# A change to a kernel

A Trainium2 kernel in raw Bass. Each change is traced through the code before it is run; then its result is given, and at the end why.

## The inputs

From the reference program:

~~~python
D_MODEL = 1024
BATCH = 1
SEQ = 256
DEPTH = 2
CHUNK = 64
N_EVEN = (DEPTH + 1) // 2
N_ODD = DEPTH // 2
POOL_WINDOWS = (2, 4, 8, 16)
N_POOL_GROUPS = 4
POOL_WIDTH = D_MODEL // 2
POOL_GROUP = POOL_WIDTH // N_POOL_GROUPS
SB_HEAD_DIM = 64
SB_HEADS = (D_MODEL // 2) // SB_HEAD_DIM
SB_WIDTH = SB_HEADS * SB_HEAD_DIM
SB_BLOCK = 128
IN_WIDTH = POOL_WIDTH + 3 * SB_WIDTH
MIX_WIDTH = POOL_WIDTH + SB_WIDTH
RW_HEAD = 64
RW_HEADS = D_MODEL // RW_HEAD
W_LORA = 64
A_LORA = 64
G_LORA = 160
GN_EPS = 64e-5
N_EXPERTS = 64
TOP_K = 8
N_GROUPS = 8
TOPK_GROUPS = 4
EXPERT_FF = 256
SHARED_FF = 256
ROUTED_SCALE = 2.5
MOE_BLOCK = 128
DN_ALPHA = (2.0 * DEPTH) ** 0.25
DN_BETA = (8.0 * DEPTH) ** -0.25
LN_EPS = 1e-5
kernel_name = 'hybrid_pool_stickbreak_rwkv7_moe'
~~~

The reference program's inputs, by name, type and shape:

~~~text
x: float32 [1, 256, 1024]
ln_mix_g: float32 [2, 1024]
ln_mix_b: float32 [2, 1024]
ln_ffn_g: float32 [2, 1024]
ln_ffn_b: float32 [2, 1024]
ab_w_in: float32 [1, 1024, 2048]
ab_pool_w: float32 [1, 4, 128, 128]
ab_pool_scale: float32 [1, 512]
ab_w_out: float32 [1, 1024, 1024]
rw_mu: float32 [1, 6, 1024]
rw_w_r: float32 [1, 1024, 1024]
rw_w_k: float32 [1, 1024, 1024]
rw_w_v: float32 [1, 1024, 1024]
rw_w_w1: float32 [1, 1024, 64]
rw_w_w2: float32 [1, 64, 1024]
rw_w0: float32 [1, 1024]
rw_a1: float32 [1, 1024, 64]
rw_a2: float32 [1, 64, 1024]
rw_a0: float32 [1, 1024]
rw_g1: float32 [1, 1024, 160]
rw_g2: float32 [1, 160, 1024]
rw_k_k: float32 [1, 1024]
rw_k_a: float32 [1, 1024]
rw_r_k: float32 [1, 16, 64]
rw_lnx_g: float32 [1, 1024]
rw_lnx_b: float32 [1, 1024]
rw_w_o: float32 [1, 1024, 1024]
moe_w_router: float32 [2, 1024, 64]
moe_e_bias: float32 [2, 64]
moe_w_gate: float32 [2, 64, 1024, 256]
moe_w_up: float32 [2, 64, 1024, 256]
moe_w_down: float32 [2, 64, 256, 1024]
moe_ws_gate: float32 [2, 1024, 256]
moe_ws_up: float32 [2, 1024, 256]
moe_ws_down: float32 [2, 256, 1024]
~~~

## The kernel

This version passes the check below. Parts that the changes do not touch are left out, as marked.

~~~python
import math
from contextlib import ExitStack
import numpy as np
import concourse.bass as bass
from concourse import mybir
P = 128
D = 1024
T = 256
TT = T // P
KT = D // P
E = 64
FF = 256
# ... lines 13 to 20 left out
PAIRS = E // 2
QUADS = E // 4
H0 = 8
HD = 64
CH = 64
# ... lines 26 to 32 left out
CB = 256
# ... lines 34 to 40 left out
ds = bass.ds
class Link:
    def __init__(self, eng, sem):
        self.eng, self.sem, self.base, self.n = eng, sem, 0, 0
# ... lines 45 to 47 left out
    def sync(self):
        self.eng.wait_ge(self.sem, self.base + self.n)
# ... lines 50 to 55 left out
def program(nc, a):
    ctx = ExitStack()
    with ctx:
        def sb(name, shape, dt=F32):
            return ctx.enter_context(nc.sbuf_tensor(name, shape, dt))
        def sem(name):
            return ctx.enter_context(nc.semaphore(name))
# ... lines 63 to 65 left out
        RING = sb("RING", [P, 3, 6144])
# ... lines 67 to 72 left out
        before = sb("before", [P, P])
        bones = sb("bones", [P, P])
# ... lines 75 to 80 left out
        m01 = sb("m01", [P, T])
        MU = sb("MU", [P, 6, KT])
        VEC = sb("VEC", [P, 8, KT])
        V_W0, V_A0, V_KK, V_KA, V_RK, V_LG, V_LB, V_1KA = range(8)
# ... lines 85 to 94 left out
        PS = ctx.enter_context(nc.psum_tensor("PS", [P, 8, 512], F32))
# ... lines 96 to 112 left out
        flat = RING[:, :, :].rearrange("p s f -> p (s f)")
# ... lines 114 to 170 left out
        WB = ax(2, 2048)
# ... lines 172 to 174 left out
        UQK = a0_(12, T)
# ... lines 176 to 188 left out
        PSC = a0b(4)
# ... lines 190 to 194 left out
        KTT = a1_(KT, T)
        SG = a1_(KT, T)
        AT = a1_(KT, T)
        RT = a1_(KT, T)
        assert a1_.at == 12288
        SGRT = AR[:, mix0:12288].rearrange("p (n k t) -> p n k t", n=4, k=KT)[:, 1::2]
        V1 = a1_(TT, D)
        GTT = a1_(KT, T)
        XX = a1_(KT, T)
        YTK = XX.rearrange("p k t -> p (k t)").rearrange("p (t d) -> p t d", t=TT)
        BONT = a1_(TT, 16)
# ... lines 206 to 209 left out
        DCE = a1_(NCH, KT)
        l1x = a1_.at
        XM = a1_(2, KT, T)
        LH = a1_(4, T)
        g2b = a1_(D)
        a1s = Area(flat, 12288, 18432)
# ... lines 216 to 227 stand in the diff
        area_b = Area(flat, 6144, 18432)
        def take(*shape):
            n = int(np.prod(shape))
            return (area_a if area_a.at + n <= area_a.end else area_b)(*shape)
        half_rows = [slice(0, CH), slice(CH, P)]
        R1 = take(2, KT, CH)
        LB = R1.rearrange("p n k t -> p (n k t)")
        LG = take(D)
        DG = [take(KT, CH) for _ in range(2)]
        XI = [take(KT, CH) for _ in range(2)]
# ... lines 238 to 240 left out
        GMB = [take(KT, 2, CH) for _ in range(NCH)]
        GMK = [take(KT, 2, CH) for _ in range(NCH)]
        UU = AT.rearrange("p k t -> p (k t)").rearrange("p (c k t) -> p c k t", c=NCH, k=KT)
        SS = KTT.rearrange("p k t -> p (k t)").rearrange("p (c k t) -> p c k t", c=NCH, k=KT)
        RES = xT[:, :, :].rearrange("p k t -> p (k t)").rearrange("p (t d) -> p t d", t=TT)
        WO = [WB[:, 0, :], WB[:, 1, :], SG.rearrange("p k t -> p (k t)"), RT.rearrange("p k t -> p (k t)")]
# ... lines 247 to 257 left out
        s_wl = [sem(f"mixer_chunk_loaded{b}") for b in range(2)]
        s_wo = [sem(f"mixer0_out{c}_loaded") for c in range(2, 4)]
        s_pj = sem("projection_done")
        s_pe = sem("projection_copied")
# ... lines 262 to 323 left out
        def load_chunk(sp, src, b, c):
            sp.dma_start(chunk(b), src[:, :, ds(c * CB, CB)]).then_inc(s_wl[b], 16)
# ... lines 326 to 333 left out
        def swapped(x):
            return x.rearrange("p (t a r) -> p t a r", t=TT, a=2)[:, :, ::-1, :]
        def project_heads(pe, x, base, chunks, tile0, x_whole=None):
            with pe.Fori(0, chunks // 2) as i:
                for b in range(2):
                    pe.wait_ge(s_wl[b], 16 * i + 16 * (base // 2 + 1))
                    for c in range(2):
                        pe.wait_ge(s_pe, 4 * i + (tile0 + 2 * b + c + 1))
                        for k in range(KT):
                            if k == KT // 2 and b == 0 and c == 0 and x_whole:
                                x_whole()
                            for h in range(2):
                                rhs = swapped(x[:, k, :]) if h else x[:, k, :]
                                ins = nc.tensor.matmul(PS[half_rows[h], 4 + 2 * b + c, 0:T],
                                                       chunk(b)[:, k, c * P + h * HD:c * P + (h + 1) * HD],
                                                       rhs, start=(k == 0), stop=(k == KT - 1))
                        ins.then_inc(s_pj, 1)
        def project_channels(pe, x, base, chunks, tile0, x_whole=None):
# ... lines 352 to 362 left out
        def project_tokens(pe, x, base, chunks, tile0, by_head=False):
            with pe.Fori(0, chunks // 2) as i:
                for b in range(2):
                    pe.wait_ge(s_wl[b], 16 * i + 16 * (base // 2 + 1))
                    for t in range(TT):
                        pe.wait_ge(s_pe, 4 * i + (tile0 + 2 * b + t + 1))
                        if by_head:
                            for h in range(2):
                                heads_of = lambda m: m.rearrange("p (j h d) -> p j h d", h=2, d=HD)[:, :, h, :]
                                for k in range(KT):
                                    for q in range(2):
                                        n = t * P + (q ^ h) * CH
                                        ins = nc.tensor.matmul(heads_of(PS[half_rows[q], 4 + 2 * b + t, 0:CB]),
                                                               x[:, k, n:n + CH], heads_of(chunk(b)[:, k, :]),
                                                               start=(k == 0), stop=(k == KT - 1))
                        else:
                            for k in range(KT):
                                ins = nc.tensor.matmul(PS[:, 4 + 2 * b + t, 0:CB], x[:, k, t * P:(t + 1) * P],
                                                       chunk(b)[:, k, :], start=(k == 0), stop=(k == KT - 1))
                        ins.then_inc(s_pj, 1)
# ... lines 383 to 391 left out
        def copy_tiles(s, dst, tile0, iters):
            with s.Fori(0, iters) as i:
                for n in range(4):
                    s.wait_ge(s_pj, 4 * i + (tile0 + n + 1))
                    nc.scalar.copy(dst[:, ds(4 * i + n, 1), :], PS[:, 4 + n:5 + n, 0:T]).then_inc(s_pe, 1)
# ... lines 397 to 504 left out
        def gp_mix0(g):
# ... lines 506 to 508 left out
            src, w = UQK[:, 0:4, :], 1
            for lv, dst in enumerate([WS1, WS2, WS1, WS2]):
# ... lines 511 to 516 left out
                src, w = dst, 2 * w
# ... lines 518 to 573 left out
        def act_mix0(s):
            s.sem_inc(s_pe, 4)
# ... lines 576 to 579 left out
            def turned(q):
# ... lines 581 to 589 left out
            nc.scalar.activation(FFT[:, :, 0:T], ZM[:, :, :], ACT.Sigmoid, scale=-1.0).then_inc(s_sig, 1)
            nc.scalar.activation(BET[:, :, :], ZM[:, :, :], ACT.Sigmoid).then_inc(s_sig, 1)
            for n in range(4):
                s.wait_ge(s_pj, 12 + n + 1)
                nc.scalar.copy(V0[:, n % 2, (n // 2) * CB:(n // 2) * CB + CB], PS[:, 4 + n, 0:CB]).then_inc(s_pe, 1)
            s.wait_ge(s_zm, 8)
            s.wait_ge(s_w, 1)
            nc.scalar.activation(FFT[:, :, 0:T], ZM[:, :, :], ACT.Sigmoid, scale=-1.0).then_inc(s_sig, 1)
            turned(0)
            nc.scalar.activation(BET[:, :, :], ZM[:, :, :], ACT.Sigmoid).then_inc(s_sig, 1)
            s.wait_ge(s_yp, 1)
            for g in range(4):
                nc.scalar.activation(CAT[:, g, :], PS[:, 4 + g // 2, (g % 2) * T:(g % 2) * T + T], ACT.Copy,
                                     scale=PSC[:, g:g + 1]).then_inc(s_cat, 1)
# ... lines 604 to 607 left out
        def dve_mix0(v, link):
# ... lines 609 to 611 left out
            nc.vector.reciprocal(ICN[:, :, :], ICN[:, :, :]).then_inc(s_l0c, 1)
            for q in range(TT):
# ... lines 614 to 616 left out
                for n in range(4):
                    nc.vector.scalar_tensor_tensor(
                        out=ZM[:, 2 * n:2 * n + 2, :], in0=PS[:, 4 * q + n, :].rearrange("p (h k) -> p h k", h=2),
                        scalar=HD ** -0.5, in1=MQ[:, q:q + 1, :].to_broadcast([P, 2, T]),
                        op0=ALU.mult, op1=ALU.add).then_inc(s_zm, 1)
                v.wait_ge(s_sig, 2 * q + 1)
                fl = lambda m: m.rearrange("p h k -> p (h k)")[:, ::-1]
                link(nc.vector.tensor_tensor_scan(out=fl(IPR), data0=fl(FFT), data1=fl(Z1), initial=1.0,
                                                  op0=ALU.mult, op1=ALU.add))
                link.sync()
                v.wait_ge(s_sig, 2 * q + 2)
                nc.vector.tensor_tensor(BET[:, :, :], BET[:, :, :], IPR[:, :, 1:T + 1], ALU.mult).then_inc(s_w, 1)
        s_lw = sem("lora_weights_loaded")
# ... lines 630 to 689 stand in the diff
            V = nc.vector
            flat2 = lambda m: m.rearrange("p k t -> p (k t)")
            copy_turned(v, nc.vector.tensor_copy, 2, 2)
            v.wait_ge(s_xT, 12)
            v.wait_ge(s_vec, 16 * 10)
# ... lines 695 to 701 stand in the diff
            for h in range(2):
                ks = slice(4 * h, 4 * h + 4)
                link(V.tensor_tensor(XX[:, ks, 1:T], xT[:, ks, 0:T - 1], xT[:, ks, 1:T], ALU.subtract))
                link(V.tensor_scalar(XX[:, ks, 0:1], xT[:, ks, 0:1], -1.0, None, ALU.mult))
# ... lines 706 to 740 stand in the diff
                                      PS[:, n, :], ALU.mult)
                if n < 3:
                    link(ins)
            ins.then_inc(r["key_norm_used"], 1)
            v.wait_ge(r["key_norm_used"], 1)
            link.sync()
            v.wait_ge(r["decays_ready"], 1)
            link(V.tensor_tensor(flat2(SG), flat2(T1), flat2(SG), ALU.mult))
            link(V.tensor_tensor(flat2(AT), flat2(AT), flat2(T1), ALU.mult))
            ends = T2[:, :, CH - 1::CH].rearrange("p k (t a) -> p t a k", t=TT)
            by_tile = DCE[:, :, :].rearrange("p (t a) k -> p t a k", t=TT)
            link(V.tensor_copy(by_tile[half_rows[0], :, :, :], ends[half_rows[0], :, :, :]))
            for par in range(2):
# ... lines 754 to 759 stand in the diff
                                             in1=RT[:, k, :], op0=ALU.mult, op1=ALU.mult)
            ins.then_inc(r["bonus_terms_ready"], 1)
            v.wait_ge(r["bonus_terms_ready"], 1)
            link(V.tensor_tensor(flat2(RT), flat2(RT), flat2(T2), ALU.mult))
            link(V.tensor_tensor(flat2(KTT), flat2(KTT), flat2(T3), ALU.mult))
            link.sync()
            v.sem_inc(r["operands_ready"], 1)
            v.wait_ge(s_pj, PROJECTED)
            v.wait_ge(r["bonus_done"], 1)
            dve_core(v, link)
        def dve_core(v, link):
            V = nc.vector
            wide = lambda m, n: m.rearrange("p (h o) -> p h o", o=1).to_broadcast([P, n, CH])
            bank = lambda b: PS[:, b, :].rearrange("p (k t) -> p k t", k=KT)
            mask = MKC[:, :, :].rearrange("p (o m) t -> p o (m t)", o=1).to_broadcast([P, 4, P])
            def masked(c, m, part, b):
                v.wait_ge(r["gram_done"], 4 * c + 2 * m + part + 1)
                dst = (GMB, GMK)[m][c][:, 4 * part:4 * part + 4, :, :].rearrange("p k m t -> p k (m t)")
                V.tensor_tensor(dst, PS[:, b, :].rearrange("p (k f) -> p k f", k=4), mask,
                                ALU.mult).then_inc(r["gram_masked"], 1)
            def factor(c, lv):
                w = c % 2
                v.wait_ge(r[f"product_done{w}"], (LEVELS + 1) * (c // 2) + lv + 1)
                dst, ready = (XI[w], r[f"factor_ready{w}"]) if lv else (DG[w], r[f"first_ready{w}"])
                V.tensor_tensor(dst, bank(4 * w), SM[:, lv:lv + 1, :].to_broadcast([P, KT, CH]),
                                ALU.mult).then_inc(ready, 1)
            def solution(c):
                v.wait_ge(r["solution_done"], c + 1)
                V.tensor_scalar(UU[:, c, :, :], bank(3), -1.0, None, ALU.mult).then_inc(r["solution_ready"], 1)
            def state(c):
                v.wait_ge(r["increment_done"], c + 1)
                dst, decay = SS[:, c + 1, :, :], wide(DCE[:, c, :], KT)
                if c == 0:
                    V.tensor_tensor(dst, bank(6), decay, ALU.mult).then_inc(r["state_ready"], 1)
                else:
                    link(V.tensor_tensor(dst, bank(6), SS[:, c, :, :], ALU.add))
                    link.sync()
                    V.tensor_tensor(dst, dst, decay, ALU.mult).then_inc(r["state_ready"], 1)
# ... lines 798 to 801 left out
            def normed(t):
# ... lines 803 to 806 left out
                V.tensor_scalar(RS[:, t, :], MVS[:, t, :, 1], GN_EPS, None, ALU.add).then_inc(r["variance_ready"], 1)
# ... lines 808 to 812 left out
                for part in range(2):
# ... lines 814 to 825 left out
                    V.tensor_tensor(y, y, RES[:, t, 512 * part:512 * part + 512],
                                    ALU.add).then_inc(r["normed_ready"], 1)
            def gated(t):
                for c in range(2):
                    v.wait_ge(r["result_turned"], 2 * t + c + 1)
                    n = t * P + c * CH
                    V.tensor_tensor(KTT[:, :, n:n + CH], bank(4 + 2 * t + c), GTT[:, :, n:n + CH],
                                    ALU.mult).then_inc(r["result_ready"], 1)
# ... lines 834 to 875 left out
            gated(0)
            stats(1)
            normed(1)
            gated(1)
        def act_mix1(s):
# ... lines 881 to 917 stand in the diff
            A = nc.scalar
            bank = lambda b: PS[:, b, :].rearrange("p (k t) -> p k t", k=KT)
            def turned(n):
                s.wait_ge(r["turned"], n + 1)
                t, m, part = n // 4, n % 4 // 2, n % 2
                A.copy((BTK, KTK)[m][t][:, 4 * part:4 * part + 4, :],
                       PS[:, (2, 3, 6, 7)[n % 4], :].rearrange("p (k t) -> p k t", k=4)).then_inc(r["turned_copied"], 1)
            def inverse(c, lv):
                w, wave = c % 2, c // 2
                if lv < LEVELS:
                    s.wait_ge(r[f"inverse_done{w}"], (LEVELS - 1) * wave + lv)
                    A.copy(DG[w], bank(4 * w)).then_inc(r[f"inverse_ready{w}"], 1)
                s.wait_ge(r[f"turned_inverse_done{w}"], LEVELS * wave + lv)
                A.copy(DT[c], bank(4 * w + 1)).then_inc(r[f"turned_inverse_ready{w}"], 1)
            def rhs(c):
                s.wait_ge(r["rhs_done"], c + 1)
                A.copy(R1[:, c % 2, :, :], bank(2)).then_inc(r["rhs_ready"], 1)
            def y_out(c):
                s.wait_ge(r["y_done"], c + 1)
                for h in range(2):
                    rows = token_rows(h, c)
# ... lines 939 to 941 left out
            def deviation(t):
                s.wait_ge(r["variance_ready"], t + 1)
                A.activation(RS[:, t, :], RS[:, t, :], ACT.Sqrt).then_inc(r["deviation_ready"], 1)
            def scale(t):
# ... lines 946 to 978 left out
            A.activation(UU[:, NCH - 1, :, :], bank(3), ACT.Copy, scale=-1.0).then_inc(r["solution_ready"], 1)
# ... lines 980 to 984 left out
        def gp_mix1(g):
            G = nc.gpsimd
            link = L[0]
            flat2 = lambda m: m.rearrange("p k t -> p (k t)")
            g.wait_ge(s_ln, 2 * TT)
            link(G.memset(OWN, 1.0))
            link(G.memset(WIN, 0.0))
            link.sync()
            for pattern, base, mult in (([[1, D]], 0, -HD), ([[-1, D]], HD - 1, HD)):
                link(G.affine_select(out=OWN, in_=OWN, compare_op=ALU.is_ge, fill=0.0, base=base, pattern=pattern,
                                     channel_multiplier=mult))
                link.sync()
# ... lines 997 to 1009 stand in the diff
                                     V1[:, t, :].rearrange("p (h d) -> p h d", h=16),
                                     BONT[:, t, :].rearrange("p (h o) -> p h o", o=1).to_broadcast([P, 16, HD]),
                                     ALU.mult))
                link.sync()
                G.tensor_tensor(RES[:, t, :], RES[:, t, :], LB, ALU.add).then_inc(r["residual_ready"], 1)
# ... lines 1015 to 1018 left out
        def unit(g, c):
            g.wait_ge(r["gram_masked"], 4 * c + 2)
            low = GMB[c][:, :, 0, :]
            nc.gpsimd.tensor_tensor(low, low, E64[:, :].rearrange("p (o t) -> p o t", o=1).to_broadcast([P, KT, CH]),
                                    ALU.add).then_inc(r["unit_ready"], 1)
        def seed(g, c):
            g.wait_ge(r["unit_ready"], c + 1)
            nc.gpsimd.tensor_tensor(DT[c], GMB[c][:, :, 0, :],
                                    SMT[:, :].rearrange("p (o t) -> p o t", o=1).to_broadcast([P, KT, CH]),
# ... lines 1028 to 1090 stand in the diff
            pe_core(pe)
        def pe_core(pe):
            mm = nc.tensor.matmul
            col = lambda k: slice(k * CH, (k + 1) * CH)
            values = lambda k, h, c: V1[token_rows(h, c), c // 2, k * P + h * HD:k * P + (h + 1) * HD]
            def grams(c, m, part, b):
                n = 4 * c + 2 * m + part
                if n >= 8:
                    pe.wait_ge(r["gram_masked"], {8: 3, 9: 4, 10: 7, 11: 8}.get(n, n - 3))
                for k, h in core[8 * part:8 * part + 8]:
                    cols = token_cols(h, c)
                    ins = mm(PS[token_rows(h, c), b, (k % 4) * P:(k % 4) * P + P], (AT, KTT)[m][half_rows[h], k, cols],
                             SGRT[half_rows[h], :, k, cols], start=True, stop=True)
                ins.then_inc(r["gram_done"], 1)
            def product(c, lv):
                w, wave = c % 2, c // 2
                if lv == 0:
                    pe.wait_ge(r["unit_ready"], c + 1)
# ... lines 1109 to 1112 left out
                for k, h in core:
                    rows = token_rows(h, c)
# ... lines 1115 to 1117 left out
            def inverse(c, lv):
# ... lines 1119 to 1124 left out
                if lv < LEVELS:
                    for k, h in core:
                        rows = token_rows(h, c)
                        ins = mm(PS[rows, 4 * w, col(k)], DT[c][rows, k, :], XI[w][rows, k, :], start=True, stop=True)
                    ins.then_inc(r[f"inverse_done{w}"], 1)
                for k, h in core:
                    rows = token_rows(h, c)
                    ins = mm(PS[rows, 4 * w + 1, col(k)], XI[w][rows, k, :], DT[c][rows, k, :], start=True, stop=True)
                ins.then_inc(r[f"turned_inverse_done{w}"], 1)
            def turn(n):
                t, m, part, b = n // 4, n % 4 // 2, n % 2, (2, 3, 6, 7)[n % 4]
                if n < 4:
                    pe.wait_ge(r["gram_masked"], 13 + n)
                else:
                    pe.wait_ge(r["turned_copied"], n - 3)
# ... lines 1140 to 1142 left out
                ins.then_inc(r["turned"], 1)
            def rhs_values(c):
# ... lines 1145 to 1148 left out
                for k, h in core:
                    rows = token_rows(h, c)
                    ins = mm(PS[rows, 2, col(k)], GMK[c][rows, k, 0, :], values(k, h, c), start=(k == 0), stop=(c == 0),
                             skip_group_check=True)
                ins.then_inc(r["rhs_begun"] if c else r["rhs_done"], 1)
            def rhs_state(c):
                pe.wait_ge(r["rhs_begun"], c)
                pe.wait_ge(r["state_ready"], c)
                for k, h in core:
                    rows = token_rows(h, c)
# ... lines 1159 to 1161 left out
            def solve(c):
# ... lines 1163 to 1167 left out
                for k, h in core:
                    rows = token_rows(h, c)
                    ins = mm(PS[rows, 3, col(k)], DT[c][rows, k, :], R1[rows, c % 2, k, :], start=True, stop=True)
                ins.then_inc(r["solution_done"], 1)
            def grow_values(c):
                if c:
                    pe.wait_ge(r["state_ready"], c)
                for k, h in core:
                    rows = token_rows(h, c)
                    mm(PS[half_rows[h], 6, col(k)], KTK[c // 2][rows, k, h * HD:(h + 1) * HD], values(k, h, c),
                       start=(k == 0), stop=False, skip_group_check=True)
            def grow_solution(c):
                pe.wait_ge(r["solution_ready"], c + 1)
                for k, h in core:
                    rows = token_rows(h, c)
# ... lines 1183 to 1185 left out
            def result_state(c):
# ... lines 1187 to 1190 left out
                ins.then_inc(r["y_begun"], 1)
            def result(c):
                if c % 2:
                    pe.wait_ge(r["y_begun"], c)
                for k, h in core:
                    rows = token_rows(h, c)
                    mm(PS[rows, 7, col(k)], GMK[c][rows, k, 1, :], values(k, h, c), start=(c == 0 and k == 0), stop=False,
                       skip_group_check=True)
                pe.wait_ge(r["solution_ready"], c + 1)
                for k, h in core:
                    rows = token_rows(h, c)
                    ins = mm(PS[rows, 7, col(k)], GMB[c][rows, k, 1, :], UU[rows, c, k, :], start=False, stop=True,
                             skip_group_check=True)
                ins.then_inc(r["y_done"], 1)
            def turn_result(t):
                for part in range(2):
                    pe.wait_ge(r["normed_ready"], 2 * t + part + 1)
                    for c in range(2):
                        for k, h in core[8 * part:8 * part + 8]:
                            rows = token_rows(h, c)
                            ins = mm(PS[half_rows[h], 4 + 2 * t + c, col(k)],
                                     YTK[rows, t, k * P + h * HD:k * P + (h + 1) * HD], ident[rows, rows],
                                     start=True, stop=True)
# ... lines 1214 to 1223 stand in the diff
            product(0, 0)
            product(1, 0)
            grams(2, 0, 0, 2)
            grams(2, 0, 1, 3)
            product(0, 1)
            product(1, 1)
# ... lines 1230 to 1311 left out
            pe.wait_ge(r["result_ready"], 4)
# ... lines 1313 to 1324 left out
        def moe_view(l):
# ... lines 1326 to 1343 left out
            def prefetch(sp):
# ... lines 1345 to 1350 left out
            def loads(sp):
# ... lines 1352 to 1358 left out
                with sp.Fori(1, PAIRS // 2) as i:
                    for half in range(2):
                        sp.wait_ge(q["gate_up_done"], 2 * i + (half - 1) + past["gate_up_done"])
                        for s in range(2):
                            load_gate_up(sp, 4 * i + 2 * half + s, 2 * half + s)
# ... lines 1364 to 1369 stand in the diff
                    sp.wait_ge(q["over_list"], 1)
                    rounds = nc.sync.value_load(cnti[0:1, 2 * l + 1:2 * l + 2], min_val=1, max_val=NOV // 2)
                    with sp.Fori(0, rounds) as i:
                        sp.wait_ge(q["over_free"], i + 1)
                        for s in range(2):
                            e = nc.sync.value_load(elist[0:1, ds(2 * i + s, 1)], min_val=0, max_val=E - 1)
# ... lines 1376 to 1432 left out
            def shared_down(pe, t, h, opens):
                for f in range(FT):
                    ins = nc.tensor.matmul(PS[:, 2 * t + h, :], HS[:, f, t * P:(t + 1) * P],
                                           wslot(-1)[2][:, f, h * 512:(h + 1) * 512], start=(opens and f == 0), stop=True,
                                           skip_group_check=True)
# ... lines 1438 to 1851 left out
        moe = [moe_view(l) for l in range(2)]
# ... lines 1853 to 1918 left out
~~~

## The check

Each version is built for the chip and then run in the instruction-level simulator with its race detector on. The run must end, and the outputs must be finite and agree with the reference within bounds. A version can fail by a data race, a semaphore race, a deadlock, NaN or inf, wrong values, a read of memory that it has not written, or a refusal by the build. The simulator fills memory that was never written with NaN and refuses most reads of bytes that still belong to an earlier tile. The race detector takes semaphore waits and drains, with what follows from them, as order. Queue order serves between TensorE's matmuls and transposes, except in the row-tile case below; on another engine it does not order a compute instruction's write after an earlier compute instruction's read, whatever the distance. It also counts as data races, when nothing orders them, two engines on one PSUM bank and 32-partition quadrant, reads included; two matmuls from different row tiles of one tiling mode into one bank and quadrant; and two Pool instructions in which different Q7 cores both read or both write the same 16 partitions, the cores being counted from each operand's start partition. A wait on an engine's compute instruction covers its earlier compute instructions. Most reads of SBUF or PSUM bytes last written under another tensor's name are refused, padding included.

## Change 1, to the kernel above

~~~diff
--- before.py
+++ after.py
@@ -216,12 +216,14 @@
         w1 = a1s(KT, 64)
         a1w = a1s(KT, 64)
         g1 = a1s(KT, 160)
-        w2 = a1s(D)
-        a2 = a1s(D)
+        w2a2 = a1s(D)
+        g1b = a1s(KT, 4, 32)
         g2a = a1s(D)
         SSQ = a1s(T)
         a1t = Area(flat, 6144, 12288)
         T1, T2, T3 = a1t(KT, T), a1t(KT, T), a1t(KT, T)
+        XMIX = [XM[:, 0, :, :], XM[:, 1, :, :], T3]
+        RWC = [flat[:, 0:2048], flat[:, 2048:4096], WB[:, 0, :], WB[:, 1, :]]
         gfl = GTT.rearrange("p k t -> p (k t)")
         OWN, WIN = gfl[:, 0:D], gfl[:, D:D + 2 * P]
         area_a = Area(AR, l1x, AFL)
@@ -630,60 +632,62 @@
         s_xm = sem("mixed_input_ready")
         s_lh = sem("lora_hidden_done")
         s_lhc = sem("lora_hidden_ready")
-        names = ["head_maps_ready", "keys_scaled", "key_squares_ready", "head_squares_done",
+        names = ["head_maps_ready", "keys_scaled", "head_squares_done",
                  "head_squares_guarded", "root_ready", "norm_ready", "norm_spread", "log_decay_ready", "key_norm_used",
                  "keys_mixed", "decays_ready", "bonus_terms_ready", "bonus_done", "bonus_ready", "operands_ready",
-                 "norm_params_loaded", "gram_done", "gram_masked", "unit_ready", "turned", "turned_copied",
+                 "norm_params_loaded", "low_ranks_out", "low_ranks_copied", "gate_weights_copied",
+                 "gate_out", "gram_done", "gram_masked", "unit_ready", "turned", "turned_copied",
                  "residual_ready", "rhs_done", "rhs_ready", "solution_done", "solution_ready", "increment_done",
                  "state_ready", "y_done", "y_copied", "variance_ready", "deviation_ready", "scales_ready", "scaled",
-                 "normed_ready", "result_turned", "result_ready", "out2_loaded", "out3_loaded", "rhs_begun", "y_begun"]
+                 "normed_ready", "result_turned", "result_ready", "rhs_begun", "y_begun"]
         names += [n + str(w) for w in range(2) for n in ("seed_ready", "first_ready", "product_done", "factor_ready",
                                                          "inverse_done", "inverse_ready", "turned_inverse_done",
                                                          "turned_inverse_ready")]
         r = {n: sem("rwkv_" + n) for n in names}
-        L1F = 10
-        TK, TW, TA, TR, TV, TG = range(16, 64, 8)
-        PROJECTED = 64
+        s_rw = [*s_wl, *s_wo]
+        RW0 = (16 * 5, 16 * 5, 16, 16)
+        TK, TR, TV = range(16, 40, 8)
+        PROJECTED = 40
         core = [(k, h) for k in range(KT) for h in range(2)]
         def token_rows(h, c):
             return half_rows[(c % 2) ^ h]
         def token_cols(h, c):
             q = 2 * (c // 2) + ((c % 2) ^ h)
             return slice(q * CH, (q + 1) * CH)
+        def load_rw(sp, src, c):
+            sp.dma_start(RWC[c].rearrange("p (k c) -> p k c", k=KT), src[:, :, c * CB:(c + 1) * CB]).then_inc(s_rw[c], 16)
+        w_key, w_rec, w_val = [a[name][0].rearrange("(p k) c -> p k c", k=KT) for name in ("rw_w_k", "rw_w_r", "rw_w_v")]
         def sp_mix1(sp):
             sp.wait_ge(s_res, 2 * TT)
-            wk, wr, wv = [a[name][0].rearrange("(p k) c -> p k c", k=KT) for name in ("rw_w_k", "rw_w_r", "rw_w_v")]
-            for c in range(2):
-                load_chunk(sp, wk, c, c)
             for dst, src in [(w1, a["rw_w_w1"][0].rearrange("(p k) c -> p k c", k=KT)),
                              (a1w, a["rw_a1"][0].rearrange("(p k) c -> p k c", k=KT)),
-                             (w2[0:64, :], a["rw_w_w2"][0]), (a2[0:64, :], a["rw_a2"][0])]:
+                             (w2a2[0:64, :], a["rw_w_w2"][0]), (w2a2[64:128, :], a["rw_a2"][0])]:
                 sp.dma_start(dst, src).then_inc(s_lw, 16)
-            for c in range(2, 4):
-                sp.wait_ge(s_pj, TK + 2 * (c - 1))
-                load_chunk(sp, wk, c % 2, c)
             load_ln(sp, 2)
-            for src, ready in ((wr, (TK + 6, TK + 8, TR + 2, TR + 4)), (wv, (TR + 6, TR + 8, TV + 2, TV + 4))):
-                for c in range(4):
-                    sp.wait_ge(s_pj, ready[c])
-                    load_chunk(sp, src, c % 2, c)
-                    if src is wr and c == 1:
-                        for dst, s_ in [(g1, a["rw_g1"][0].rearrange("(p k) c -> p k c", k=KT)),
-                                        (g2a, a["rw_g2"][0][0:P, :]), (g2b[0:32, :], a["rw_g2"][0][P:160, :])]:
-                            sp.dma_start(dst, s_).then_inc(s_lw, 16)
+            for dst, src in [(g1, a["rw_g1"][0].rearrange("(p k) c -> p k c", k=KT)), (g2a, a["rw_g2"][0][0:P, :])]:
+                sp.dma_start(dst, src).then_inc(s_lw, 16)
+            for j in range(4):
+                sp.dma_start(g2b[32 * j:32 * j + 32, :], a["rw_g2"][0][P:160, :]).then_inc(s_lw, 16)
+            for c in range(4):
+                sp.wait_ge(s_pj, TK + 2 * c + 2)
+                load_rw(sp, w_rec, c)
+            for c in range(4):
+                sp.wait_ge(s_pj, TR + 2 * c + 2)
+                load_rw(sp, w_val, c)
+            sp.wait_ge(s_pj, TV + 4)
+            moe[1]["prefetch"](sp)
             wo = a["rw_w_o"][0].rearrange("(k p) c -> p k c", p=P)
             for c in range(2):
                 sp.wait_ge(s_pj, TV + 6 + 2 * c)
-                load_chunk(sp, wo, c, c)
-            sp.wait_ge(s_pj, PROJECTED)
+                sp.dma_start(WO[c].rearrange("p (k c) -> p k c", k=KT),
+                             wo[:, :, c * CB:(c + 1) * CB]).then_inc(s_rw[2 + c], 16)
             sp.wait_ge(r["bonus_done"], 1)
             for dst, name in ((LG, "rw_lnx_g"), (LB, "rw_lnx_b")):
                 sp.dma_start(dst, a[name][0:1, :].to_broadcast([P, D])).then_inc(r["norm_params_loaded"], 16)
-            moe[1]["prefetch"](sp)
             sp.wait_ge(r["y_done"], NCH)
             for c in range(2, 4):
                 sp.dma_start(WO[c].rearrange("p (k c) -> p k c", k=KT),
-                             wo[:, :, c * CB:(c + 1) * CB]).then_inc(r[f"out{c}_loaded"], 16)
+                             wo[:, :, c * CB:(c + 1) * CB]).then_inc(s_rw[c - 2], 16)
             for e in range(2):
                 moe[1]["load_expert"](sp, e, e)
         def dve_mix1(v, link):
@@ -695,7 +699,7 @@
             link(V.tensor_scalar(VEC[:, V_1KA, :], VEC[:, V_KA, :], -1.0, 1.0, ALU.mult, ALU.add))
             def mix(buf, m, tiles=range(KT)):
                 for k in tiles:
-                    ins = V.scalar_tensor_tensor(out=XM[:, buf, k, :], in0=XX[:, k, :], scalar=MU[:, m, k:k + 1],
+                    ins = V.scalar_tensor_tensor(out=XMIX[buf][:, k, :], in0=XX[:, k, :], scalar=MU[:, m, k:k + 1],
                                                  in1=xT[:, k, :], op0=ALU.mult, op1=ALU.add)
                 ins.then_inc(s_xm, 1)
             MR, MW, MK_, MV, MA, MG = range(6)
@@ -706,35 +710,32 @@
                 link.sync()
                 mix(0, MK_, range(4 * h, 4 * h + 4))
             mix(1, MW)
+            mix(2, MA)
             v.wait_ge(s_pj, TK + 8)
-            mix(0, MA)
+            for h in range(2):
+                mix(0, MR, range(4 * h, 4 * h + 4))
             v.wait_ge(s_pe, 4 + TK + 8)
             for k in range(KT):
                 ins = V.tensor_scalar(T1[:, k, :], KTT[:, k, :], VEC[:, V_KK, k:k + 1], None, ALU.mult)
             ins.then_inc(r["keys_scaled"], 1)
+            v.wait_ge(r["head_squares_done"], 1)
+            V.tensor_scalar(SSQ, PS[:, 1, 0:T], 1e-24, None, ALU.max).then_inc(r["head_squares_guarded"], 1)
             v.wait_ge(s_lh, 1)
-            mix(1, MR)
-            v.wait_ge(s_lh, 2)
-            mix(0, MV)
-            v.wait_ge(s_pe, 4 + TW + 8)
-            for k in range(KT):
-                link(V.tensor_tensor_scan(out=T3[:, k, :], data0=m01[:, :], data1=SG[:, k, :], initial=0.0,
-                                          op0=ALU.mult, op1=ALU.add))
+            mix(1, MV)
+            for h in range(2):
+                v.wait_ge(r["low_ranks_copied"], 8 * h + 8)
+                for k in range(4 * h, 4 * h + 4):
+                    link(V.tensor_tensor_scan(out=T3[:, k, :], data0=m01[:, :], data1=SG[:, k, :], initial=0.0,
+                                              op0=ALU.mult, op1=ALU.add))
+                for k in range(4 * h, 4 * h + 4):
+                    link(V.tensor_scalar(T2[:, k, :], AT[:, k, :], VEC[:, V_KA, k:k + 1], VEC[:, V_1KA, k:k + 1],
+                                         ALU.mult, ALU.add))
             link.sync()
             V.tensor_tensor(flat2(SG), flat2(T3), flat2(SG), ALU.subtract).then_inc(r["log_decay_ready"], 1)
-            v.wait_ge(s_pe, 4 + TA + 8)
-            for k in range(KT):
-                link(V.tensor_scalar(T2[:, k, :], AT[:, k, :], VEC[:, V_KA, k:k + 1], VEC[:, V_1KA, k:k + 1],
-                                     ALU.mult, ALU.add))
-            link.sync()
+            v.wait_ge(r["root_ready"], 1)
+            V.reciprocal(SSQ, SSQ).then_inc(r["norm_ready"], 1)
             v.wait_ge(r["keys_scaled"], 1)
             V.tensor_tensor(flat2(KTT), flat2(KTT), flat2(T2), ALU.mult).then_inc(r["keys_mixed"], 1)
-            v.wait_ge(r["head_squares_done"], 1)
-            V.tensor_scalar(SSQ, PS[:, 0, 0:T], 1e-24, None, ALU.max).then_inc(r["head_squares_guarded"], 1)
-            v.wait_ge(r["root_ready"], 1)
-            V.reciprocal(SSQ, SSQ).then_inc(r["norm_ready"], 1)
-            v.wait_ge(s_pj, TR + 8)
-            mix(1, MG)
             v.wait_ge(r["norm_spread"], 1)
             for n in range(4):
                 ins = V.tensor_tensor(flat2(T1)[:, 512 * n:512 * n + 512], flat2(T1)[:, 512 * n:512 * n + 512],
@@ -754,6 +755,8 @@
                 link(V.tensor_copy(by_tile[half_rows[1], :, par, :], ends[half_rows[1], :, 1 - par, :]))
             link.sync()
             link(V.tensor_tensor(flat2(AT), flat2(AT), flat2(T3), ALU.mult))
+            v.wait_ge(s_pj, TR + 8)
+            mix(0, MG)
             v.wait_ge(s_pe, 4 + TR + 8)
             for k in range(KT):
                 ins = V.scalar_tensor_tensor(out=T1[:, k, :], in0=KTT[:, k, :], scalar=VEC[:, V_RK, k:k + 1],
@@ -881,37 +884,51 @@
             A = nc.scalar
             flat2 = lambda m: m.rearrange("p k t -> p (k t)")
             s.wait_ge(s_xT, 12)
-            copy_tiles(s, KTT, TK, 2)
+            for n in range(KT):
+                s.wait_ge(s_pj, TK + n + 1)
+                A.copy(KTT[:, n, :], PS[:, 4 + n % 4, 0:T])
+                A.activation(RT[:, n, :], PS[:, 4 + n % 4, 0:T], ACT.Square,
+                             scale=VEC[:, V_KK, n:n + 1]).then_inc(s_pe, 1)
             s.wait_ge(s_lh, 1)
             A.activation(LH[0:64, 0, :], PS[0:64, 0, 0:T], ACT.Tanh).then_inc(s_lhc, 1)
-            s.wait_ge(s_lh, 2)
-            A.copy(LH[0:64, 1, :], PS[0:64, 1, 0:T]).then_inc(s_lhc, 1)
-            for m in range(2):
-                dst = (SG, AT)[m]
-                with s.Fori(0, 2) as i:
-                    for n in range(4):
-                        s.wait_ge(s_pj, 4 * i + ((TW, TA)[m] + n + 1))
-                        A.activation(dst[:, ds(4 * i + n, 1), :].rearrange("p o t -> p (o t)"), PS[:, 4 + n, 0:T],
-                                     ACT.Sigmoid, bias=VEC[:, V_W0 + m, ds(4 * i + n, 1)]).then_inc(s_pe, 1)
+            A.copy(LH[64:128, 0, :], PS[64:128, 0, 0:T]).then_inc(s_lhc, 1)
+            def receptance(tiles):
+                for n in tiles:
+                    s.wait_ge(s_pj, TR + n + 1)
+                    A.copy(RT[:, n, :], PS[:, 4 + n % 4, 0:T]).then_inc(s_pe, 1)
+            def low_ranks(h):
+                for n in range(4 * h, 4 * h + 4):
+                    s.wait_ge(r["low_ranks_out"], n + 1)
+                    for m in range(2):
+                        A.activation((SG, AT)[m][:, n, :], PS[:, 2 * m + n % 4 // 2, (n % 2) * T:(n % 2) * T + T],
+                                     ACT.Sigmoid, bias=VEC[:, V_W0 + m, n:n + 1]).then_inc(r["low_ranks_copied"], 1)
+            def values(tiles):
+                for n in tiles:
+                    s.wait_ge(s_pj, TV + n + 1)
+                    A.copy(V1[:, n % 2, (n // 2) * CB:(n // 2) * CB + CB], PS[:, 4 + n % 4, 0:CB]).then_inc(s_pe, 1)
+            low_ranks(0)
+            receptance(range(0, 2))
+            low_ranks(1)
             s.wait_ge(r["head_squares_guarded"], 1)
             A.activation(SSQ, SSQ, ACT.Sqrt).then_inc(r["root_ready"], 1)
-            s.wait_ge(r["head_squares_done"], 1)
-            copy_tiles(s, RT, TR, 2)
+            receptance(range(2, 6))
             s.wait_ge(r["log_decay_ready"], 1)
             s.wait_ge(r["keys_mixed"], 1)
             A.activation(flat2(T2), flat2(T3), ACT.Exp, scale=-CDEC)
             A.activation(flat2(SG), flat2(SG), ACT.Exp, scale=-CDEC)
             A.activation(flat2(T3), flat2(T3), ACT.Exp, scale=CDEC).then_inc(r["decays_ready"], 1)
-            with s.Fori(0, 2) as i:
-                for n in range(4):
-                    s.wait_ge(s_pj, 4 * i + (TV + n + 1))
-                    A.copy(V1[:, n % 2, ds((2 * i + n // 2) * CB, CB)], PS[:, 4 + n, 0:CB]).then_inc(s_pe, 1)
-            s.wait_ge(s_lh, 4)
-            A.activation(LH[:, 2, :], PS[:, 2, 0:T], ACT.Sigmoid).then_inc(s_lhc, 1)
-            A.activation(LH[0:32, 3, :], PS[0:32, 3, 0:T], ACT.Sigmoid).then_inc(s_lhc, 1)
-            copy_tiles(s, GTT, TG, 2)
+            receptance(range(6, 8))
+            values(range(0, 2))
+            s.wait_ge(s_lh, 3)
+            A.activation(LH[:, 2, :], PS[:, 0, 0:T], ACT.Sigmoid).then_inc(s_lhc, 1)
+            A.activation(LH[:, 3, :], PS[:, 1, 0:T], ACT.Sigmoid).then_inc(s_lhc, 1)
+            values(range(2, 4))
             s.wait_ge(r["bonus_done"], 1)
-            A.copy(BONT[:, :, :].rearrange("p t h -> p (t h)"), PS[:, 0, 0:TT * 16]).then_inc(r["bonus_ready"], 1)
+            A.copy(BONT[:, :, :].rearrange("p t h -> p (t h)"), PS[:, 3, 0:TT * 16]).then_inc(r["bonus_ready"], 1)
+            for n in range(4):
+                s.wait_ge(r["gate_out"], n + 1)
+                A.copy(GTT[:, n::4, :], PS[:, n, :].rearrange("p (m t) -> p m t", m=2))
+            values(range(4, 8))
             s.wait_ge(s_pe, 4 + PROJECTED)
             act_core(s)
         def act_core(s):
@@ -997,13 +1014,15 @@
             link(G.tensor_copy(WIN[:, P - 2:P], bones[:, 0:P:HD]))
             link.sync()
             g.sem_inc(r["head_maps_ready"], 1)
-            g.wait_ge(r["keys_scaled"], 1)
-            G.tensor_tensor(flat2(RT), flat2(T1), flat2(T1), ALU.mult).then_inc(r["key_squares_ready"], 1)
+            g.wait_ge(s_lw, 16 * 10)
+            G.tensor_copy(g1b, g1[:, :, P:160].rearrange("p k (o c) -> p k o c", o=1).to_broadcast([P, KT, 4, 32])).then_inc(
+                r["gate_weights_copied"], 1)
             for c in range(2):
                 unit(g, c)
             for c in range(2):
                 seed(g, c)
             g.wait_ge(r["bonus_ready"], 1)
+            g.wait_ge(s_pe, 4 + PROJECTED)
             g.wait_ge(r["norm_params_loaded"], 32)
             for t in range(TT):
                 link(G.tensor_tensor(RES[:, t, :].rearrange("p (h d) -> p h d", h=16),
@@ -1028,63 +1047,105 @@
                                     ALU.mult).then_inc(r[f"seed_ready{c % 2}"], 1)
         def pe_mix1(pe):
             mm = nc.tensor.matmul
-            def hidden_low_rank(x, w, c0, m, bank):
-                for k in range(KT):
-                    ins = mm(PS[0:m, bank, 0:T], w[:, k, c0:c0 + m], XM[:, x, k, :], start=(k == 0), stop=(k == KT - 1))
-                ins.then_inc(s_lh, 1)
-            def out_heads(tile0, w, x):
-                for n in range(KT):
+            def heads_chunk(m, tile0, c, x, x_whole=None):
+                pe.wait_ge(s_rw[c], RW0[c] + 16 * (m + 1))
+                w = RWC[c].rearrange("p (k c) -> p k c", k=KT)
+                for j in range(2):
+                    n = 2 * c + j
                     pe.wait_ge(s_pe, tile0 + n + 1)
+                    for k in range(KT):
+                        if x_whole and n == 0 and k == KT // 2:
+                            pe.wait_ge(s_xm, x_whole)
+                        for h in range(2):
+                            ins = mm(PS[half_rows[h], 4 + n % 4, 0:T], w[:, k, j * P + h * HD:j * P + (h + 1) * HD],
+                                     swapped(x[:, k, :]) if h else x[:, k, :], start=(k == 0), stop=(k == KT - 1))
+                    ins.then_inc(s_pj, 1)
+            def values_chunk(c, x):
+                pe.wait_ge(s_rw[c], RW0[c] + 16 * 3)
+                heads_of = lambda m: m.rearrange("p (j h d) -> p j h d", h=2, d=HD)
+                w = RWC[c].rearrange("p (k c) -> p k c", k=KT)
+                for t in range(TT):
+                    pe.wait_ge(s_pe, TV + 2 * c + t + 1)
                     for h in range(2):
-                        ins = mm(PS[half_rows[h], 4 + n % 4, 0:T], w[:, n * P + h * HD:n * P + (h + 1) * HD],
-                                 swapped(x) if h else x, start=True, stop=True)
+                        for k in range(KT):
+                            for q in range(2):
+                                n = t * P + (q ^ h) * CH
+                                ins = mm(heads_of(PS[half_rows[q], 4 + (2 * c + t) % 4, 0:CB])[:, :, h, :], x[:, k, n:n + CH],
+                                         heads_of(w[:, k, :])[:, :, h, :], start=(k == 0), stop=(k == KT - 1))
                     ins.then_inc(s_pj, 1)
-            def out_low_rank(tile0, parts):
-                for n in range(KT):
-                    pe.wait_ge(s_pe, tile0 + n + 1)
-                    for j, (w, h) in enumerate(parts):
-                        ins = mm(PS[:, 4 + n % 4, 0:T], w[:, n * P:(n + 1) * P], h, start=(j == 0), stop=(j == len(parts) - 1))
-                    ins.then_inc(s_pj, 1)
+            def low_ranks(half):
+                if half:
+                    pe.wait_ge(r["low_ranks_copied"], 8)
+                for n in range(4 * half, 4 * half + 4):
+                    for h in range(2):
+                        for m in range(2):
+                            x = LH[half_rows[m], 0, :]
+                            ins = mm(PS[half_rows[h], 2 * m + n % 4 // 2, (n % 2) * T:(n % 2) * T + T],
+                                     w2a2[half_rows[m], n * P + h * HD:n * P + (h + 1) * HD],
+                                     swapped(x) if h else x, start=True, stop=True)
+                    ins.then_inc(r["low_ranks_out"], 1)
             pe_transpose(pe, 2, 0)
             pe_transpose(pe, 2, 1)
             pe.wait_ge(s_xT, 12)
             pe.wait_ge(s_xm, 1)
-            project_heads(pe, XM[:, 0, :, :], L1F, 4, TK, lambda: pe.wait_ge(s_xm, 2))
+            for c in range(4):
+                heads_chunk(0, TK, c, XMIX[0], 2)
             pe.wait_ge(s_lw, 16 * 4)
-            for n, w in enumerate((w1, a1w)):
-                pe.wait_ge(s_xm, 3 + n)
-                hidden_low_rank(1 - n, w, 0, 64, n)
-            pe.wait_ge(s_lhc, 1)
-            out_heads(TW, w2[0:64, :], LH[0:64, 0, :])
-            pe.wait_ge(s_lhc, 2)
-            out_heads(TA, a2[0:64, :], LH[0:64, 1, :])
+            pe.wait_ge(s_xm, 4)
+            for k in range(KT):
+                for m, w in enumerate((w1, a1w)):
+                    ins = mm(PS[half_rows[m], 0, 0:T], w[:, k, :], XMIX[1 + m][:, k, :], start=(k == 0), stop=(k == KT - 1))
+            ins.then_inc(s_lh, 1)
             pe.wait_ge(r["head_maps_ready"], 1)
-            pe.wait_ge(r["key_squares_ready"], 1)
+            pe.wait_ge(s_pe, 4 + TK + 8)
             for k in range(KT):
                 c0 = P - 2 - 2 * k
-                ins = mm(PS[:, 0, 0:T], WIN[:, c0:c0 + P], RT[:, k, :], start=(k == 0), stop=(k == KT - 1))
+                ins = mm(PS[:, 1, 0:T], WIN[:, c0:c0 + P], RT[:, k, :], start=(k == 0), stop=(k == KT - 1))
             ins.then_inc(r["head_squares_done"], 1)
+            pe.wait_ge(s_lhc, 2)
+            pe.wait_ge(r["head_squares_guarded"], 1)
+            low_ranks(0)
             pe.wait_ge(s_xm, 5)
-            project_heads(pe, XM[:, 1, :, :], L1F + 4, 4, TR)
+            heads_chunk(1, TR, 0, XMIX[0], 6)
+            low_ranks(1)
+            heads_chunk(1, TR, 1, XMIX[0])
+            heads_chunk(1, TR, 2, XMIX[0])
             pe.wait_ge(r["norm_ready"], 1)
+            pe.wait_ge(r["low_ranks_copied"], 16)
             for k in range(KT):
                 ins = mm(PS[:, k // 2, (k % 2) * T:(k % 2) * T + T], OWN[:, k * P:(k + 1) * P], SSQ, start=True, stop=True)
             ins.then_inc(r["norm_spread"], 1)
-            pe.wait_ge(s_xm, 6)
-            project_tokens(pe, XM[:, 0, :, :], L1F + 8, 4, TV, True)
-            pe.wait_ge(s_lw, 16 * 7)
+            heads_chunk(1, TR, 3, XMIX[0])
             pe.wait_ge(s_xm, 7)
+            values_chunk(0, XMIX[1])
+            pe.wait_ge(s_lw, 16 * 10)
+            pe.wait_ge(r["gate_weights_copied"], 1)
+            pe.wait_ge(s_xm, 8)
             pe.wait_ge(r["key_norm_used"], 1)
-            hidden_low_rank(1, g1, 0, P, 2)
-            hidden_low_rank(1, g1, P, 32, 3)
-            pe.wait_ge(s_lhc, 4)
-            out_low_rank(TG, [(g2a, LH[:, 2, :]), (g2b[0:32, :], LH[0:32, 3, :])])
+            for n, w in enumerate((g1[:, :, 0:P], g1b.rearrange("p k o c -> p k (o c)"))):
+                for k in range(KT):
+                    ins = mm(PS[:, n, 0:T], w[:, k, :], XMIX[0][:, k, :], start=(k == 0), stop=(k == KT - 1))
+                ins.then_inc(s_lh, 1)
+            values_chunk(1, XMIX[1])
             pe.wait_ge(r["bonus_terms_ready"], 1)
             for t in range(TT):
                 for k in range(KT):
-                    ins = mm(PS[:, 0, 16 * t + 2 * k:16 * t + 2 * k + 2], T1[:, k, t * P:(t + 1) * P], bones[:, 0:P:HD],
+                    ins = mm(PS[:, 3, 16 * t + 2 * k:16 * t + 2 * k + 2], T1[:, k, t * P:(t + 1) * P], bones[:, 0:P:HD],
                              start=True, stop=True)
             ins.then_inc(r["bonus_done"], 1)
+            values_chunk(2, XMIX[1])
+            pe.wait_ge(s_lhc, 4)
+            pe.wait_ge(r["bonus_ready"], 1)
+            for n in range(KT):
+                mm(PS[:, n % 4, (n // 4) * T:(n // 4) * T + T], g2a[:, n * P:(n + 1) * P], LH[:, 2, :],
+                   start=(n < 4), stop=False, skip_group_check=True)
+            for n in range(KT):
+                rows = slice(32 * (n % 4), 32 * (n % 4) + 32)
+                ins = mm(PS[:, n % 4, (n // 4) * T:(n // 4) * T + T], g2b[rows, n * P:(n + 1) * P], LH[rows, 3, :],
+                         start=False, stop=True, skip_group_check=True)
+                if n >= 4:
+                    ins.then_inc(r["gate_out"], 1)
+            values_chunk(3, XMIX[1])
             pe.wait_ge(s_pe, 4 + PROJECTED)
             pe.wait_ge(r["bonus_ready"], 1)
             pe.wait_ge(r["operands_ready"], 1)
@@ -1214,10 +1275,7 @@
                         if part:
                             ins.then_inc(r["result_turned"], 1)
             def loaded(c):
-                if c < 2:
-                    pe.wait_ge(s_wl[c], 16 * ((L1F + 12) // 2 + 1))
-                else:
-                    pe.wait_ge(r[f"out{c}_loaded"], 16)
+                pe.wait_ge(s_rw[(2, 3, 0, 1)[c]], RW0[(2, 3, 0, 1)[c]] + 16 * 4)
             for c in range(2):
                 for n in range(4):
                     grams(c, n // 2, n % 2, 4 * c + n)
@@ -1364,6 +1422,13 @@
                         sp.wait_ge(q["down1"], 2 * i + (half - 1) + past["down1"])
                         for s in range(2):
                             load_down(sp, 4 * i + 2 * half + s, 2 * half + s)
+                if l == 0:
+                    sp.wait_ge(q["shared_gate_up"], 1)
+                    for c in range(2):
+                        load_rw(sp, w_key, c)
+                    sp.wait_ge(q["gate_up_done"], PAIRS)
+                    for c in range(2, 4):
+                        load_rw(sp, w_key, c)
                 sp.wait_ge(q["count_ready"], 1 + past["count_ready"])
                 most = nc.sync.value_load(cnti[0:1, 2 * l:2 * l + 1], min_val=0, max_val=T)
                 with sp.If(most > CAP):
~~~

### Trace

1. Hunks in order.
- Areas: `w2`, `a2` become `w2a2` (two 64-row halves). `g1b = a1s(KT, 4, 32)` takes the other 1024 elements. `XMIX` adds T3 as a third buffer, and `RWC` lists four weight chunks: two in `flat`, two in `WB`.
- Semaphores: three names go, four come (`low_ranks_out`, `low_ranks_copied`, `gate_weights_copied`, `gate_out`). `TK, TR, TV` = 16, 24, 32, and `PROJECTED` = 40.
- `sp_mix1`: ten DMAs on `s_lw`, chunk loads on `s_rw`, an earlier prefetch of `moe[1]`.
- `dve_mix1`: mix order, SSQ from bank 1, scans by halves.
- `act_mix1`: key copy plus Square, then `low_ranks`, `receptance`, `values`, and gate copies from banks 0 to 3.
- `gp_mix1`: key squares leave, the `g1b` copy enters.
- `pe_mix1`: rewritten with row-packed low ranks.
- `loaded(c)` and the layer-0 `loads`: new counts, and key chunks loaded during the earlier MoE.

2. Do the weight counts match? `RW0` is (80, 80, 16, 16). Key loads bring 96/96/32/32, `w_rec` +32, `w_val` +48, output +64. `heads_chunk(0..1)` waits `RW0[c] + 16 * (m + 1)`, `values_chunk` `+ 16 * 3`, `loaded` `+ 16 * 4` on (2, 3, 0, 1). WO[0], WO[1] go on `s_rw[2 + c]`, WO[2], WO[3] on `s_rw[c - 2]`. The counts agree. Each reload waits for its chunk's last reader: `TK + 2 * c + 2`, `TR + 2 * c + 2`, and TV+6, TV+8 for WB. What WB and the ring hold during MoE layer 0 lies in left-out lines, as does the body of `prefetch`.

3. `s_lw`: four loads, then `g1`, `g2a` and four `g2b`, ten in all. PE waits `16 * 4` while the later six may be in flight. Could they fill the count? The Trainium skill's DMA page warns of exactly this for DMAs sharing one semaphore. In the old text `g1` was issued after `s_pj` TK+8, which PE signals just before its own 64 wait, so there too nothing put that wait before the later increments. `load_ln` is left out. This stays a possible semaphore race; nothing printed shows the check reporting it.

4. Mix buffers. `s_xm`: key halves 1, 2; MW 3; MA 4; MR halves 5, 6; MV 7; MG 8. PE waits 1 and 2, 4, 5 and 6, 7, 8. Buffer 0 is rewritten after `s_pj` TK+8 and again after TR+8, buffer 1 after `s_lh` 1. T3 is overwritten by the scan only after `low_ranks_copied` 8, which follows PE's hidden-layer matmuls through `s_lhc` and `low_ranks_out`. Closed.

5. Key tiles. ACT runs `A.copy(KTT[:, n, :], ...)` and a Square into RT, with `then_inc(s_pe, 1)` on the second, which covers the first. VEC is loaded by then: ACT waits `s_pj`, PE waited `s_xm` 1, DVE waited `s_vec`. Tile n waits `tile0 + n + 1`: n = 0 needs 17 of an initial 4 + 16 = 20; n = 4 needs 21, the copy of tile 0; n = 7 needs 24, the copy of tile 3. RT is read by PE after `s_pe` 28 and rewritten by ACT after `s_pj` TR+1, later on PE. Closed.

6. Hidden low rank: both halves write bank 0 at column tiles 0 and 64 with K = 128, so one row tile and separate quadrants. ACT reads bank 0 after `s_lh` 1. Meanwhile PE writes bank 1 for the head squares, and DVE reads that after `head_squares_done`. No bank is shared. Closed.

7. `low_ranks(0)` on PE. It waits `s_lhc` 2 and `head_squares_guarded`, so banks 0 and 1 are free. Output is `PS[half_rows[h], 2 * m + n % 4 // 2, (n % 2) * T:(n % 2) * T + T]`.
- n = 0: banks 0 and 2, columns 0:256. `low_ranks_out` = 1.
- n = 1: banks 0 and 2, columns 256:512. `low_ranks_out` = 2.
- n = 2, 3: banks 1 and 3, the two halves. `low_ranks_out` = 3, 4.
Row tile m = 0 writes banks 0, 1 and m = 1 writes 2, 3, so row tiles do not meet in a bank. Single matmuls with start and stop lose nothing when the second tile clears the bits.

8. ACT side: `s.wait_ge(r["low_ranks_out"], n + 1)`. For n = 0 it waits 1, then reads `PS[:, 0, 0:256]` and `PS[:, 2, 0:256]` on all 128 partitions. Does anything hold PE's n = 1 matmuls until that read ends, or the read until they end? PE's loop has no wait between n = 0 and n = 1; its only wait, `low_ranks_copied` 8, stands ahead of half 1. ACT's wait of 1 is met before n = 1 completes. So PE writes bank 0, columns 256:512, in the quadrants ACT is reading. The Trainium skill's PSUM page states that a different address in the same bank and quadrant still collides. The pair is unordered.

9. The same occurs at n = 2 (wait 3) against tile 3 in banks 1 and 3, and in half 1 at n = 4 (wait 5) against tile 5 and n = 6 (wait 7) against tile 7. For odd n the bank is complete: n = 1 waits 2 and no later write reaches bank 0 before `low_ranks_copied` 8. Half 1 against half 0 is guarded by that wait. So the even tiles are the fault.

10. Gate, for comparison: `start=(n < 4)` into bank n % 4, then row tiles of 32 rows into the same bank number, so each bank sees one 32-row tile. The increment comes only for n >= 4, when bank n - 4 is finished, and ACT reads bank n after `gate_out` n + 1. Bank 0 at n = 0 follows PE's tile 4, and tile 5 goes to bank 1. Earlier readers are covered by `s_lhc` 4, `key_norm_used` and `bonus_ready`. Replicated `g1b` columns give the 32 hidden rows in each quadrant, matching four copies of `g2b`. Closed.

11. Norm spread writes banks 0 to 3 after `low_ranks_copied` 16 and signals once at the end; DVE reads after it. Bonus sits in bank 3 after `key_norm_used`. Closed.

12. Cycle? ACT: low_ranks(0), R tiles 0-1, low_ranks(1), Sqrt, R 2-5, exps, R 6-7. PE: low_ranks(0), R chunk 0, low_ranks(1), chunks 1 and 2, spread, chunk 3. Chunk 2 needs `s_pe` 29 and 30, the copies of R 0 and 1. Chunk 3 needs 31 and 32, R 2 and 3, which ACT makes after TR+6. DVE reaches `norm_ready` after low_ranks(1) and Sqrt. MG follows TR+8 and `decays_ready`, neither behind `s_lh` 3. No cycle appears.

13. Ranking: the unordered PE write and ACT read of one bank and quadrant at n = 0 is fixed by the printed waits and independent of schedule for an order-based detector. The `s_lw` count comes earlier in the run but is only possible, since in the old text too nothing put that wait before the later increments. The forecast is a data race of the PSUM bank kind in `low_ranks`.

Verdict before the run: it fails with a data race (chance of passing: 6 in 100).

### Result

The version failed with a semaphore race.

~~~text
SemaphoreRace: PE (I-3626) waits for semaphore $131 lora_weights_loaded >= 64, which can be met by SP (I-265) (incremented it to 16), SP (I-266) (incremented it to 32), SP (I-267) (incremented it to 48), SP (I-268) (incremented it to 64) and also by SP (I-274) (incremented it to 112), SP (I-275) (incremented it to 128), SP (I-276) (incremented it to 144), SP (I-277) (incremented it to 160): on hardware the wait may pass after either.
~~~

## Trying a fix

Step 3 found it: PE's `16 * 4` is the message's 64; SP increments to 112 through 160 are the four `g2b` loads. SP must await the first four before issuing later loads. Steps 8 and 9's bank fault also needs a wait for each tile pair.

~~~diff
--- before.py
+++ after.py
@@ -665,4 +665,5 @@
                 sp.dma_start(dst, src).then_inc(s_lw, 16)
             load_ln(sp, 2)
+            sp.wait_ge(s_lw, 16 * 4)
             for dst, src in [(g1, a["rw_g1"][0].rearrange("(p k) c -> p k c", k=KT)), (g2a, a["rw_g2"][0][0:P, :])]:
                 sp.dma_start(dst, src).then_inc(s_lw, 16)
@@ -899,5 +900,5 @@
             def low_ranks(h):
                 for n in range(4 * h, 4 * h + 4):
-                    s.wait_ge(r["low_ranks_out"], n + 1)
+                    s.wait_ge(r["low_ranks_out"], n // 2 * 2 + 2)
                     for m in range(2):
                         A.activation((SG, AT)[m][:, n, :], PS[:, 2 * m + n % 4 // 2, (n % 2) * T:(n % 2) * T + T],
~~~

Every later `s_lw` increment now follows the four that PE counts, so none can stand in for them, and no semaphore is added. ACT waits for 2, 4, 6 and 8 in `low_ranks`; PE has no wait inside a half, so no cycle arises. The remaining risk is a fault hidden behind these, most likely in the early `prefetch` or the key loads, whose memory rests on left-out lines. Chance of passing: 72 in 100.

The patched version passed the check.

The pass confirms that both patched waits together satisfy the check, not each alone, nor, unrun there, a chip. The SP wait cures the reported fault but gives up overlap between the first four loads and everything SP issues after it. "SP must await" is too strong: a separate semaphore for the later six would also serve. ACT gives up starting an even tile early. The named `prefetch` risk was a guess at left-out lines.

## Why change 1 failed

An increment that a `wait_ge` does not count is safe when it is ordered after the wait or after the increments the wait counted; here the later loads' increments were neither. The Trainium skill's DMA page adds that later DMAs' early engine completions can fill a shared count. Before the change, `TK + 8` held the later loads back to just in front of PE's wait. A chip is exposed too: PE could read unlanded weights (not run).

The trace in hindsight. Step 3 found the place and rightly called it a possible semaphore race, but set it aside because "nothing printed shows the check reporting it". The check lists a semaphore race as a failure. It rightly saw the old issue behind `TK + 8`, and that there too nothing put the wait before the later increments, but took that as a sign for the new version, which has no printed wait between the first four loads and the later ones. Step 13 then ranked it below the other fault as "only possible", although the wait stands before `low_ranks(0)` in PE's program and a detector by order needs no unlucky schedule. Step 12 is wrong that ACT copies R 2 and 3 after TR+6: `receptance` waits for `TR + n + 1`, so TR+3 and TR+4, which chunk 1 signals. This does not bring in a cycle.

Steps 7 to 9 named a second fault: PE's tile n = 1 writes the bank ACT reads for n = 0. The failing run did not report it. In the patched version ACT waits `n // 2 * 2 + 2`, so both tiles of a bank are done first; no run tested the code with only the semaphore mended. By the PSUM page that collision would be real on a chip (not run).

To carry over. When a change moves DMAs on a shared semaphore ahead of the wait that used to gate them, check whether any wait for a partial total can now be met by the later loads. The DMA page's remedy is one semaphore per in-flight slot; here a wait on the issuing engine for the partial total, placed before the later loads, cured the reported fault.
